# A change to a kernel

A Trainium2 kernel in raw Bass. Each change is traced through the code before it is run; then its result is given, and at the end why.

## The inputs

From the reference program:

~~~python
D_MODEL = 2048
BATCH = 1
SEQ = 512
DEPTH = 1
MEM_LEN = 256
MIX_W = D_MODEL
LRU_W = MIX_W // 4
LRU_BLOCKS = 4
LRU_CONV = 4
LRU_C = 8.0
ML_W = 3 * MIX_W // 8
ML_HEADS = 4
ML_DH = ML_W // ML_HEADS
ML_QKV_BLOCK = 4
ML_CONV = 4
ML_CHUNK = 128
MO_W = MIX_W - LRU_W - ML_W
MO_HEADS = 6
MO_DH = MO_W // MO_HEADS
MOBA_BLOCK = 256
MOBA_TOPK = 3
MOBA_Q_CHUNK = 16
XA_HEADS = 4
XA_DH = 128
XA_W = XA_HEADS * XA_DH
RMS_EPS = 1e-6
LN_EPS = 1e-5
NEG_INF = -1e30
SPLIT_SIZES = (LRU_W, LRU_W, ML_W, ML_W, ML_W, ML_HEADS, ML_HEADS, MO_W, MO_W, MO_W, MO_W)
IN_COLS = sum(SPLIT_SIZES)
SPLIT_POINTS = tuple(int(v) for v in np.cumsum(SPLIT_SIZES)[:-1])
N_MEM = 256
EPS = 1e-6
NEG = -1e30
POOL_WINDOWS = (2, 4, 8, 16)
POOL_GROUPS = 4
POOL_GW = D_MODEL // 8
POOL_W = POOL_GROUPS * POOL_GW
SWA_CONFIGS = ((128, 1), (512, 4), (2048, 16))
SWA_GROUPS = 3
SWA_HPG = 4
SWA_HEADS = SWA_GROUPS * SWA_HPG
HEAD_DIM = 128
SWA_QKV = SWA_HEADS * HEAD_DIM
BLK = 128
GLA_HEADS = 4
def setup_inputs(seed=0):
    out = dict(first_inputs(seed))
    for name, value in second_inputs(seed + 1).items():
        if name != "x":
            out[name + "_2"] = value
    return out
def setup_inputs(seed=0):
    import zlib
    import numpy as np
    out = dict(_drawn_inputs(seed))
    spreads = {}
    factors = {'lru_ba': 8.0,
     'lru_bx': 8.0,
     'ml_conv_b': 3.846,
     'ml_bi': 8.0,
     'ml_norm_g': 5.972,
     'xa_norm_g': 8.0,
     'mem_norm_g': 8.0,
     'g_mem_2': 8.0,
     'pool_scale_2': 21.849,
     'w_alpha_2': 4.757,
     'b_alpha_2': 8.0,
     'g_gla_2': 8.0,
     'w_br_swa_2': 3.183}
    for name, (base, spread) in spreads.items():
        noise = np.random.default_rng([zlib.crc32(name.encode()), seed]).standard_normal(out[name].shape)
        drawn = base * np.exp(spread * noise) if base else spread * noise
        out[name] = jnp.asarray(drawn.astype(out[name].dtype))
    for name, factor in factors.items():
        out[name] = (out[name] * factor).astype(out[name].dtype)
    return out
~~~

## The kernel

This version passes the check below. Parts that the changes do not touch are left out, as marked.

~~~python
from contextlib import ExitStack
import concourse.bass as bass
from concourse import mybir
ALU = mybir.AluOpType
ACT = mybir.ActivationFunctionType
AX = mybir.AxisListType.X
F32 = mybir.dt.float32
F32R = mybir.dt.float32r
U32 = mybir.dt.uint32
P = 128
T = 512
NT = T // P
D = 2048
# ... lines 14 to 70 left out
class Events:
    def __init__(self, sem, names):
        self.sem, self.names = sem, names.split()
# ... lines 74 to 78 left out
        self.eng, self.sem, self.base, self.n = eng, sem, 0, 0
# ... lines 80 to 87 left out
        self.before = self.base + self.n
# ... lines 89 to 92 left out
def build(nc, a, out, stop=None):
    with ExitStack() as ctx:
        base = (nc.sbuf_base + 63) // 64 * 64
        place = [base]
        def take(size):
            at = place[0]
            place[0] += (size + 63) // 64 * 64
            return at
        def at(name, shape, offset, dt=F32):
            return nc.alloc_sbuf_tensor_at(name, shape, dt, offset=offset)
        def keep(name, shape, dt=F32):
# ... lines 104 to 106 left out
            return at(name, shape, take(n), dt)
        class Region:
            def __init__(self, *stretches):
                self.stretches = [list(s) for s in stretches]
            def __call__(self, name, shape, dt=F32):
# ... lines 112 to 115 left out
                for s in self.stretches:
                    if s[0] + n <= s[1]:
                        s[0] += n
                        return at(name, shape, s[0] - n, dt)
# ... lines 120 to 123 left out
        ht_hi = at("ht_hi", [P, KT, T], ht_hi_at, F32R)
        ht_lo = at("ht_lo", [P, KT, T], ht_lo_at, F32R)
# ... lines 126 to 129 left out
        xy = at("xy", [P, KT, T], xy_at)
        kv1_at = take(8192)
        k1, v1 = at("k1", [P, 4, M], kv1_at), at("v1", [P, 4, 2, P], kv1_at + 4096)
        kv2_at = take(8192)
        k2, v2 = at("k2", [P, 4, M], kv2_at), at("v2", [P, 4, 2, P], kv2_at + 4096)
# ... lines 135 to 148 left out
            return ctx.enter_context(nc.psum_tensor(name, [P, 512], F32))
        proj = [psum("proj0"), psum("proj1")]
        S = [psum(f"s{i}") for i in range(4)]
        TB = [psum("t0"), psum("t1")]
        def sem(name):
            return ctx.enter_context(nc.semaphore(name))
        raw_ready = [sem(f"raw_ready{i}") for i in range(RING)]
        mem_half_ready = sem("mem_half_ready")
        hi_done, lo_done, half_done = sem("hi_done"), sem("lo_done"), sem("half_done")
        part_done = sem("part_done")
        bank_free = [sem("bank_free0"), sem("bank_free1")]
        ht_ready, yh_ready = sem("ht_ready"), sem("yh_ready")
        dve_chain, act_chain = sem("dve_chain"), sem("act_chain")
        dve_phase, act_phase = sem("dve_phase"), sem("act_phase")
        norms_in, params_in, consts_built = sem("norms_in"), sem("params_in"), sem("consts_built")
        mem_in = [[sem(f"mem{x}_in{c}") for c in range(4)] for x in range(2)]
        x_in, weights_in = [sem(f"x_in{t}") for t in range(NT)], sem("weights_in")
        spilled, out_done = sem("spilled"), sem("out_done")
        tile_in = [sem("tile_in0"), sem("tile_in1")]
        def events(name, names):
            return Events(sem(name), names)
        x_spill = nc.dram_tensor("x_spill", (KT, P, T), F32, kind="Internal").ap()
        x3_spill = nc.dram_tensor("x3_spill", (T, D), F32, kind="Internal").ap()
        def wait(eng, ev, name, task=0):
            eng.wait_ge(ev.sem, ev.value(name, task))
        pro = Region((m_at, m_end))
        mem_tok = pro("mem_tok", [P, 4, D])
        x_t = at("x_t", [P, KT, T], m_at)
        stack = [pro(f"stack{i}", [P, P]) for i in range(3)]
        lru_wa, lru_wx = pro("lru_wa", [P, 4, P]), pro("lru_wx", [P, 4, P])
        x_tok = at("x_tok", [P, NT, D], xy_at)
        r_in = small[:, 32:40]
        r_mem, r_x = pro("r_mem", [P, T]), pro("r_x", [P, T])
        mlg_raw, mlg_w = pro("mlg_raw", [P, KT, 8]), pro("mlg_w", [P, KT * 16 + 112], F32R)
        unread = at("unread", [P, D], kv1_at)
        r_diag = at("r_diag", [P, 8, P], kv2_at)
        x_n = [at(f"x_n{i}", [P, T], kv2_at + 4096 + 2048 * i) for i in range(2)]
        lru = Region((m_at, m_at + 32768))
        l_xp = lru("l_xp", [P, 3 + T])
        l_w = lru("l_w", [P, 2, P])
        l_xc, l_tr, l_ti, l_t, l_rd, l_q, l_a, l_s, l_h, l_tz, l_sz = [
            lru(f"l_{n}", [P, T]) for n in "xc tr ti t rd q a s h tz sz".split()]
        ml = Region((m_at, m_at + 27648), (m_at + 32768, m_end))
        mb = Region((m_at + 27648, m_at + 32768))
        m_up, m_uc = ml("m_up", [P, 3 + T]), ml("m_uc", [P, T])
        m_q, m_k = ml("m_q", [P, 4, T]), ml("m_k", [P, 3, T])
        m_h = ml("m_h", [P, NT, 2, ML_DH])
        m_e = [at("m_e0", [P, 1280], xy_at + 10 * 2048), ml("m_e1", [P, 1280])]
        m_bd = mb("m_bd", [P, 3, 3, P])
        m_neg = mb("m_neg", [P, P])
        m_v = ml("m_v", [P, NT, 2, ML_DH + 1])
        m_sm = ml("m_sm", [P, 72])
        m_wd, m_bdmask = at("m_wd", [P, 3, 6, 4], xy_at + 7 * 2048), at("m_bdmask", [P, P], xy_at + 8 * 2048)
        mr = Region((xy_at + 10 * 2048, xy_at + 16 * 2048))
        r_ig, r_f, r_b, r_r = [mr(f"r_{n}", [P, T]) for n in "ig f b r".split()]
        m_g, m_gc = mr("m_g", [P, T]), mr("m_gc", [P, NT, P])
        m_vc = m_uc
        mo = Region((m_at, m_end))
        a_v, a_q, a_k, a_vt, a_z = [mo(f"a_{n}", [P, T]) for n in "v q k vt z".split()]
        a_l, a_pt = mo("a_l", [P, 1280]), mo("a_pt", [P, NT, T])
        a_st = mo("a_st", [P, 12])
        a_strip = mo("a_strip", [P, T])
        nrm = Region((m_at, m_end))
        n_acc, n_sq, n_x0, n_x1, n_rstd, n_t0, n_t1 = [
            nrm(f"n_{n}", [P, T]) for n in "acc sq x0 x1 rstd t0 t1".split()]
        b_q = nrm("b_q", [P, T])
        b_st = [nrm(f"b_st{i}", [P, 12]) for i in range(2)]
        b_l = [nrm("b_l0", [P, 1024]), at("b_l1", [P, 1024], m_at + 8192)]
        b_pt = nrm("b_pt", [P, 1024])
        o_at = m_at + 13 * 2048 + 64
        behind_x3 = Region((o_at, m_end))
        o_hi, o_lo = behind_x3("o_hi", [P, 4, T], F32R), behind_x3("o_lo", [P, 4, T], F32R)
        n_ss = behind_x3("n_ss", [P, 48])
# ... lines 222 to 228 stand in the diff
        g_kkt, g_at, g_mask = [gl(f"g_{n}", [P, NT, P]) for n in "kkt at mask".split()]
        g_keep = gl("g_keep", [P, T // 2])
        g_wh = gl("g_wh", [32, P])
        g_st = gl("g_st", [P, 7, GLA_DV])
        g_z = gl("g_z", [P, 2, T])
        g_o = at("g_o", [P, NT, GLA_DV], gl.stretches[2][0])
        g_kt, g_kk, g_x, g_b, g_e, g_y, g_qt = [gl(f"g_{n}", [P, T]) for n in "kt kk x b e y qt".split()]
        g_lr = gl("g_lr", [32, T])
        g_dec = [small[:, 20:28], small[:, 28:36]]
        g_sq, g_rs = small[:, 36:40], small[:, 44:48]
        mg = Region((m_at + 32768, m_end))
        e_th, e_tmp = [mg("e_th0", [P, T]), mg("e_th1", [P, T])], mg("e_tmp", [P, T])
        yh = at("yh", [P, 8, T], m_at, F32R)
        yl = at("yl", [P, 8, T], m_at + 16384, F32R)
        y_f = at("y_f", [P, 8, T], m_at + 16384)
        sw = Region((m_at + 8192, m_at + 16384), (m_at + 24576, m_end), (kv1_at, kv1_at + 8192))
        w_l, w_pt = sw("w_l", [P, 1920]), sw("w_pt", [P, 2, T])
        w_vt = sw("w_vt", [P, 3, T])
        w_fwd, w_bwd = sw("w_fwd", [P, P]), sw("w_bwd", [P, P])
        w_v, w_q, w_k, w_z = [sw(f"w_{n}", [P, T]) for n in "v q k z".split()]
        w_strip4, w_strip16 = sw("w_strip4", [P, P]), sw("w_strip16", [P, P])
        w_strip1 = sw("w_strip1", [P, M])
        w_st, w_sel, w_spread = sw("w_st", [P, 96]), sw("w_sel", [P, 64]), sw("w_spread", [P, 96])
        w_near, w_far, w_nat = w_st[:, 0:8], w_st[:, 8:24], w_st[:, 24:40]
        w_wt, w_den, w_a, w_ac = w_st[:, 40:52], w_st[:, 52:64], w_st[:, 64:76], w_st[:, 76:84]
        w_top, w_mod4, w_part8 = w_st[:, 84:88], w_st[:, 88:92], w_st[:, 92:96]
        po = Region((m_at + 32768, m_end), (kv1_at, kv1_at + 8192), (kv2_at, kv2_at + 8192))
        p_w = at("p_w", [P, 4, 2, 2, P], kv1_at)
        po.stretches.pop(1)
        p_u = [po(f"p_u{i}", [P, 16 + T]) for i in range(2)]
        p_s = [po(f"p_s{i}", [P, 16 + T]) for i in range(2)]
        p_p = [po(f"p_p{i}", [P, T]) for i in range(2)]
        p_z, p_rc = po("p_z", [P, T]), po("p_rc", [P, 4, 16])
        mm = Region((m_at + 32768, m_end), (kv1_at, kv1_at + 8192))
        c_q, c_z0, c_z1 = [mm(f"c_{n}", [P, T]) for n in "q z0 z1".split()]
        c_z = [c_z0, c_z1]
        c_st = mm("c_st", [P, 12])
        c_l = at("c_l", [P, 1024], kv1_at)
        c_pt = at("c_pt", [P, 2, T], kv1_at + 4096)
        x3t = at("x3t", [P, NT, D], m_at)
        g_row = at("g_row", [P, D], m_at + 32768)
        y_tok = at("y_tok", [P, NT, D], xy_at)
        y_ss, y_v, y_r = small[:, 20:36], small[:, 36:40], small[:, 44:48]
        r_x3, r_h2 = small[:, 40:44], small[:, 44:48]
        w1, w2 = a["w_in"][0], a["w_in_2"][0]
        x_r = small[:, 38:42]
        HT_X, HT_Y, HT_X1, HT_U, HT_H2, HT_MERGED = range(0, 6 * KT, KT)
        Z_X1 = 1
        YH_XA, YH_GLA, YH_SWA, YH_MEM, YH_POOL, YH_END = 0, 4, 12, 16, 20, 28
        A_MO, A_XA, A_MEM = 0, 6, 10
        def ready(n):
            return not isinstance(n, int) or n > 0
        def classes(t):
            return t.rearrange("p (i c b) -> p b c i", c=4, b=4)
        def need(eng, s, n):
            if ready(n):
                eng.wait_ge(s, n)
        att_s, att_l, att_e, att_p, att_c = [sem(f"att_{n}") for n in
                                             "scores logits exps probs_t probs_copied".split()]
        att_o, att_ok, att_y, att_vt, att_vc = [sem(f"att_{n}") for n in
                                                        "out out_kept y v_t v_copied".split()]
        att_k, att_rc, att_w = [sem(f"att_{n}") for n in "k sums_inverted weighted".split()]
        norm_sum, norm_root, norm_t, norm_hi = [sem(f"norm_{n}") for n in "sum root t hi".split()]
        norm_sq, norm_acc = sem("norm_sq"), sem("norm_acc")
        par_pe, par_dve = sem("par_pe"), sem("par_dve")
        mem_t = [sem("mem_t0"), sem("mem_t1")]
        mem_hi, mem_ready = sem("mem_hi"), [sem("mem_ready0"), sem("mem_ready1")]
        in_ss, in_root, in_rec, in_diag, r_rows, r_mem_kept = [sem(f"in_{n}") for n in "ss root rec diag rows mem_kept".split()]
        r_x_kept, k1_kept = sem("in_x_kept"), sem("k1_kept")
        xt_pe, xt_x = sem("xt_pe"), sem("xt_x")
        lru_pe, lru_act, lru_dve = events("lru_pe", "gates"), events("lru_act", "z i t root"), \
            events("lru_dve", "xc s y")
        mlg_in, mlg_hi, mlg_ready, mlg_done = [sem(f"mlg_{n}") for n in "in hi ready done".split()]
        mlg_pe, mlg_act, mlg_dve = events("mlg_pe", "gates g"), events("mlg_act", "ln rows gc"), \
            events("mlg_dve", "rows")
        ml_pe = events("ml_pe", "qk0 v0 qk1 v1 qk2 la0 lb0 v2 o0 la1 o1 sa0 sb0 sc0 lb1 num0 o2 sa1 sb1 sc1 num1 "
                       "y0 y1 y2")
        ml_act = events("ml_act", "th0 q0 th1 vt0 q1 th2 vt1 q2 o0 f0 d0 vt2 o1 f1 d1 o2 z0 z1 root z2")
        ml_dve = events("ml_dve", "uc0 k0 v0 uc1 k1 v1 uc2 k2 v2 ot0 ot1 ea0 eb0 ec0 h0 ot2 ea1 eb1 ec1 h1 hn y")
        gla_pe = events("gla_pe", "kk at kv o ot")
        gla_wh, gla_zp, gla_ln, gla_bc, gla_ex = [sem(f"gla_{n}") for n in "wh zp ln bc ex".split()]
        gla_act = events("gla_act", "z0 z1 sq root hi0 hi1")
        gla_kkt_done, gla_qt = sem("gla_kkt_done"), sem("gla_qt")
        gla_dve = events("gla_dve", "kt kk at st o")
        gla_yd = events("gla_yd", "y0 y1")
# ... lines 314 to 320 stand in the diff
        swa_act = events("swa_act", "e2 w z n0 n1 n2 n3 c0 c1 c2 c3")
        mem_act = events("mem_act", "z")
        moz_act = events("moz_act", "z")
        merge_th = [sem("merge_th0"), sem("merge_th1")]
        pool_pe, pool_act, pool_dve = events("pool_pe", "mix"), events("pool_act", "z0 hi0 z1 hi1"), \
            events("pool_dve", "p y0 y1")
        ml_gate, ml_conv, ml_var = events("ml_gate", "rows"), sem("ml_conv"), sem("ml_var")
        yh_f, yh_hi = [sem(n) for n in "yh_f yh_hi".split()]
        merged_done, lru_c, lru_lam = sem("merged_done"), sem("lru_c"), sem("lru_lam")
        n_x = [n_x0, n_x1]
        gate_rows, gate_sel = xy[:, 9, :], small[:, 40:48]
        m_hf = m_h[:].rearrange("p c h d -> p (c h d)")
        ML_AT = (0, 512, 1024, 896)
        def m_ew(hh, kt, t, n=1):
            at0 = ML_AT[kt] + (t - kt) * P
            return m_e[hh][:, at0:at0 + n * P]
        def m_out(hh, t):
            return S[2 * hh + t // 2][:, t % 2 * 256:t % 2 * 256 + ML_DH + 1]
        m_hr = m_h[:].rearrange("p c h d -> p c (h d)")
        m_mv = m_sm[:, 32:48].rearrange("p (k s) -> p k s", s=2)
        y2_pe, y2_act, y2_dve = sem("y2_pe"), sem("y2_act"), sem("y2_dve")
        fin_ss, fin_root, fin_rstd, fin_out = sem("fin_ss"), sem("fin_root"), sem("fin_rstd"), sem("fin_out")
        x3_in, x3_scaled, g_row_in = sem("x3_in"), sem("x3_scaled"), sem("g_row_in")
        NPAR_DMA = sum(len(x) for x in STACKS[1:]) + 2
        CONSTS = 7 + len(MO_SLOPES) + len(SWA_SLOPES)
        BANKS = [S, [proj[0], proj[1], TB[0], TB[1]]]
        VB = [[TB[0], TB[1], proj[0], proj[1]], S]
        MEM_V, MEM_K, X_BANK = [proj, S[0:2]], [TB, S[2:4]], [proj[0], proj[1], TB[0], TB[1]]
        OUT_PARTS = [(t, c, c + n) for t, n in enumerate((1024, 1024, 1024, T)) for c in range(0, D, n)]
        def th(b, j):
            return 4 * b + j + 1
        def gla_kv(c):
            bank = (S[1], S[2], S[3], TB[1])[2 * (c % 2) + c // 4]
            x = (c // 2) % 2
            return bank[:, x * GLA_DV:(x + 1) * GLA_DV]
        named = {"mix_norm_g": a["mix_norm_g"][0], "xa_norm_g": a["xa_norm_g"][0],
                 "mem_norm_g": a["mem_norm_g"][0], "final_norm_g": a["final_norm_g"],
                 "g_pre": a["g_pre_2"][0], "g_post": a["g_post_2"][0], "g_mem": a["g_mem_2"][0],
                 "lru_conv_w": a["lru_conv_w"][0].rearrange("j c -> (j c)"), "lru_conv_b": a["lru_conv_b"][0],
                 "lru_ba": a["lru_ba"][0], "lru_bx": a["lru_bx"][0], "lru_lambda": a["lru_lambda"][0],
                 "ml_conv_w": a["ml_conv_w"][0].rearrange("j c -> (j c)"), "ml_conv_b": a["ml_conv_b"][0],
                 "ml_norm_g": a["ml_norm_g"][0], "pool_scale": a["pool_scale_2"][0],
                 "b_alpha": a["b_alpha_2"][0], "g_gla": a["g_gla_2"][0],
                 "b_merge": a["b_merge_2"][0].rearrange("b c -> (b c)")}
        def stack_rows(eng, s, part=slice(None)):
            rows, r = [], 0
            for name, n in STACKS[s]:
                rows.append((name, r, n))
                r += n
            for name, r, n in rows[part]:
                eng.dma_start(stack[s][r:r + n, :], named[name].rearrange("(k p) -> k p", p=P)).then_inc(
                    params_in if s else norms_in, 16)
        block = ctx.enter_context(nc.Block())
        @block.sync
        def _(sp):
            def half(b, j, src, n=P, ks=8, off=0, s=None):
                slot = j % RING
                if s is None:
                    need(sp, lo_done, th(b, j) - RING)
                dst = raw[:, slot, :].rearrange("p (k n) -> p k n", n=P)[:, off:off + ks, 0:n]
                sp.dma_start(dst, src.rearrange("(k p) n -> p k n", p=P)).then_inc(
                    raw_ready[slot] if s is None else s, 16)
            def unit(b, j, w, c):
                half(b, j, w[0:1024, bass.ds(c, P)])
                half(b, j + 1, w[1024:2048, bass.ds(c, P)])
            def loop(name, count, per, body):
                with sp.Fori(1, count + 1) as i:
                    body(H4[name] + (i - 1) * (per // RING), i - 1)
            wkv = [a["xa_wkv"][0], a["w_mem_kv_2"][0]]
            def mem_rows(x, c):
                cc = slice(512 * c, 512 * c + 512)
                sp.dma_start(mem_tok[:, 2 * x:2 * x + 2, cc], a["mem_2" if x else "mem"][0][:, cc].rearrange(
                    "(t p) n -> p t n", p=P)).then_inc(mem_in[x][c], 16)
# ... lines 394 to 542 left out
        def _(pe):
# ... lines 544 to 938 left out
            def x2_rows(g):
                pe.wait_ge(bank_free[0], Q2["xwo"] + 2 * g + 2)
                pe.wait_ge(bank_free[1], Q2["xwo"] + 2 * g + 2)
                for t in range(NT):
                    if g:
                        pe.wait_ge(x3_kept, 4 * g - 3 + t)
# ... lines 945 to 972 left out
            for t in range(2):
                pe.wait_ge(x3_kept, 13 + t)
                v_rows(1, t, range(4))
            pe.wait_ge(x3_kept, 16)
# ... lines 977 to 1234 left out
        def _(act):
# ... lines 1236 to 1258 left out
            act.activation(unread[:, 0:1], ones[:, 0:1], ACT.Square)
# ... lines 1260 to 1267 left out
            def in_square(n):
# ... lines 1269 to 1277 left out
                act.activation(unread[:], src, ACT.Square, accum_out=r_in[:, n:n + 1]).then_inc(in_ss, 1)
# ... lines 1279 to 1323 left out
            def squares(src, dst, n, gain=1.0, added=None):
                need(act, norm_acc, n if added is None else added)
                act.activation(dst, src, ACT.Square, scale=gain).then_inc(norm_sq, 1)
# ... lines 1327 to 1491 left out
            def exps(n, st, l, geo, masked):
                offs = [sum(g[1] for g in geo[:t]) * P for t in range(NT)]
                for t, (b0, nb) in enumerate(geo):
                    act.wait_ge(att_l, n * 4 + t + 1)
                    lt = l[:, offs[t]:offs[t] + nb * P]
                    act.activation(lt, lt if masked else S[t][:, 0:nb * P], ACT.Exp, bias=st[:, t:t + 1],
                                   accum_out=st[:, 4 + t:5 + t]).then_inc(att_e, 1)
# ... lines 1499 to 1564 left out
                for k in ks:
                    act.activation(ht_hi[:, k, :], xy[:, k, :], ACT.Copy, scale=col("xa_norm_g", k)).then_inc(norm_hi, 1)
            i = KT // 2 - 1
            wout_iter(i + H4["wout"], i + Q2["wout"], i, False, us=(0,))
            ahead(i + H4["wout"], 2)
            unit_in(i + H4["wout"], 2)
            x1_highs(range(8))
            ahead(H4["xq"], 0, 1)
            act.wait_ge(bank_free[1], i + Q2["wout"] + 1)
            x1_highs(range(8, 12))
            squares(xy[:, KT - 1, :], n_sq[:], Z_X1 + KT - 1)
            x1_highs(range(12, KT))
            ahead(H4["xq"], 1, 1)
            nt = {"rstd": n_rstd, "t": [n_t0, n_t1]}
            def xa_query(h):
                unit_in(H4["xq"], 2 * h + 1)
                act.wait_ge(att_s, 4 * (A_XA + h))
                act.activation(b_q[:], proj[h % 2][:], ACT.Copy, scale=HEAD_SCALE).then_inc(bank_free[h % 2], 1)
            def xa_exps(h, ts=range(NT)):
                st = b_st[h % 2]
                for t in ts:
                    act.wait_ge(att_l, (A_XA + h) * 4 + 2 * (t // 2) + 2)
                    act.activation(b_l[h % 2][:, t * M:(t + 1) * M], S[XA_SCORES[h][t // 2]][:, t % 2 * M:t % 2 * M + M],
                                   ACT.Exp, bias=st[:, t:t + 1], scale=x_r[:, t:t + 1], accum_out=st[:, 4 + t:5 + t]
                                   ).then_inc(att_e, 1)
            def xa_copies(h, ts):
                for t in ts:
                    act.wait_ge(att_p, (A_XA + h) * 4 + t + 1)
                    act.activation(b_pt[:, t * M:(t + 1) * M], TB[t % 2][:, 0:M], ACT.Copy).then_inc(att_c, 1)
            def xa_high(h):
                act.wait_ge(att_o, A_XA + h + 1)
                act.activation(o_hi[:, h, :], S[XA_OUT[h]][:], ACT.Copy).then_inc(yh_hi, 1)
            def xa_weighted(h):
                weighted(A_XA + h, b_st[h % 2], b_l[h % 2], FULL)
            xa_query(0)
            ahead(H4["xq"], 2)
            act.wait_ge(norm_sum, 1)
            act.activation(x_r, TB[1][:, 0:16].rearrange("p (t c) -> p t c", c=4)[:, :, 0], ACT.Sqrt, scale=1.0 / D,
                           bias=eps_rms).then_inc(norm_root, 1)
            act.dma_start(gf_row[:], a["final_norm_g"].rearrange("(o d) -> o d", o=1).to_broadcast([P, D])).then_inc(gf_in, 16)
            xa_query(1)
            ahead(H4["xq"], 4)
            xa_exps(0)
            xa_weighted(0)
            xa_exps(1)
            xa_weighted(1)
            xa_copies(0, (0, 1))
            xa_query(2)
            xa_copies(0, (2, 3))
            xa_high(0)
            ahead(H4["xq"], 6)
            xa_exps(2)
            xa_weighted(2)
            xa_copies(1, (0, 1))
            xa_query(3)
            xa_copies(1, (2, 3))
            xa_exps(3, (0, 1))
            xa_high(1)
            xa_copies(2, (0, 1))
            xa_exps(3, (2, 3))
            xa_copies(2, (2, 3))
            xa_weighted(3)
            xa_copies(3, (0, 1))
            xa_high(2)
            xa_copies(3, (2, 3))
            xa_high(3)
            act.dma_start(lr_raw[:], w2[:, C_GLR:C_GLR + 16].rearrange("(k p) n -> p k n", p=P)).then_inc(lr_in, 16)
            def x2_square(g, t):
                act.wait_ge(x2_t, 4 * g + t + 1)
                need(act, x2_sq, 4 * g + t)
                act.activation(n_t0[:], S[t][:], ACT.Square, accum_out=n_ss[:, 4 * t + g:4 * t + g + 1]).then_inc(x2_sq, 1)
            def x3_square(g, t):
# ... lines 1637 to 1646 stand in the diff
                elif n == KT - 1:
                    ahead(H4["gv"], 0, 1)
                elif n == KT:
                    ahead(H4["gv"], 1, 1)
                g, s = (n - 5) // 4, (n - 5) % 4
                if n >= 5 and s < 2:
                    x2_square(g, 2 * s)
                    x2_square(g, 2 * s + 1)
                elif n >= 5:
                    x3_square(g, 2 * s - 4)
                    x3_square(g, 2 * s - 3)
                    if s == 2:
                        x3_store(g)
                if n < KT:
                    act.wait_ge(bank_free[n % 2], Q2["xwo"] + n // 2 + 1)
                    act.activation(ht_hi[:, n, :], xy[:, n, :], ACT.Copy, scale=col("g_pre", n)).then_inc(norm_hi, 1)
            for t in range(NT):
                x2_square(3, t)
            for t in range(NT):
                x3_square(3, t)
            x3_store(3)
            act.wait_ge(x2_ms, 1)
            act.activation(small[:, 40:48], small[:, 40:48], ACT.Sqrt).then_inc(x2_root, 1)
            act.wait_ge(lr_in, 16)
            act.activation(lr_w[:, 0:KT * 32].rearrange("p (k n) -> p k n", n=32)[:, :, 0:16], lr_raw[:], ACT.Copy
                           ).then_inc(lr_hi, 1)
# ... lines 1673 to 1678 stand in the diff
            def v_kept(blk):
                for t in range(2):
                    act.wait_ge(gv_done, 4 * blk + t + 1)
                    act.activation(g_vt[:, t, blk * T:blk * T + T], VB[blk][t][:], ACT.Copy, scale=r_h2[:, t:t + 1]
                                   ).then_inc(gv_act, 1)
            for k in range(KT):
                ahead(H4["gv"], k + 2, 1)
                if k == KT - 2:
                    v_kept(0)
# ... lines 1688 to 1694 stand in the diff
                    unit_in(b, j + 1)
                    need(act, bank_free[1], q)
                    act.activation(e_th[t % 2][:], proj[0][:], ACT.Tanh, scale=0.5,
                                   bias=par[:, bass.ds(n + PARAM["b_merge"] + branch * KT, 1)]
                                   ).then_inc(bank_free[0], 1)
                def four(i, last=False):
                    b = i * 3 + b0
                    for t in range(4):
                        if t < 3 or not last:
                            ahead(b, 2 + 3 * t, 3)
                            gate(b, 2 + 3 * t, i * 4 + q0 + t, i * 4 + (t + 1), t + 1)
                if "first" in parts:
                    gate(b0, 0, q0, 0, 0)
                if "rest" in parts:
                    with act.Fori(0, 3) as i:
                        four(i)
                    four(3, True)
                    ahead(b0 + 9, 11, 1)
            def gla_highs(i):
                for x in range(2):
                    wait(act, gla_yd, f"y{x}", i)
                    act.activation(yh[:, 2 * i + x, :], y_f[:, 2 * i + x, :], ACT.Copy).then_inc(gla_act.sem, 1)
            def gla_gate(i, x):
                unit_in(H4["gla"] + 2 * i, 5 + 2 * x)
                act.activation(g_z[:, x, :], proj[x][:], ACT.Tanh, scale=0.5).then_inc(gla_act.sem, 1)
            def gla_root(i):
                wait(act, gla_pe, "o", i)
                for p2 in range(4):
                    o = (S[0], TB[0])[p2 // 2][:, (p2 % 2) * 256:(p2 % 2) * 256 + 256]
                    ins = act.activation(y_f[:, 2 * i + 1, 0:256], o, ACT.Square, accum_out=g_sq[:, p2:p2 + 1])
                    if p2 < 3:
                        link(ins)
                ins.then_inc(gla_act.sem, 1)
                wait(act, gla_act, "sq", i)
                act.activation(g_rs, g_sq, ACT.Sqrt, scale=1.0 / GLA_DV, bias=eps_rms).then_inc(gla_act.sem, 1)
            def gla_kkt(i):
                wait(act, gla_pe, "kk", i)
                act.activation(g_kkt[:], TB[0][:].rearrange("p (c n) -> p c n", n=P), ACT.Copy).then_inc(gla_kkt_done, 1)
            def gla_logs(i):
                act.wait_ge(gla_zp, i + 1)
                link(act.activation(g_x[:], S[3][:], ACT.Identity, bias=col("b_alpha", i)))
                if i < GLA_HEADS - 1:
                    wh_load(i + 1)
                link(act.activation(g_e[:], g_x[:], ACT.Abs))
                link(act.activation(g_e[:], g_e[:], ACT.Exp, scale=-1.0))
                act.activation(g_e[:], g_e[:], ACT.Ln, bias=ones[:, 0:1]).then_inc(gla_ln, 1)
            def gla_exps(i):
                act.wait_ge(gla_bc, i + 1)
                link.inc(act.activation(g_e[:], g_b[:], ACT.Exp, scale=1.0 / 16))
                link.inc(act.activation(g_y[:], g_b[:], ACT.Exp, scale=-1.0 / 16))
                link.inc(act.activation(g_x[:], g_x[:], ACT.Exp, scale=1.0 / 16))
                act.activation(g_dec[i % 2], g_b[:].rearrange("p (c n) -> p c n", n=64)[:, :, 63], ACT.Exp,
                               scale=1.0 / 16).then_inc(gla_ex, 1)
            for i in range(GLA_HEADS):
                last = i == GLA_HEADS - 1
                b = H4["gla"] + 2 * i
                if i:
                    ahead(b, 0)
                    gla_gate(i - 1, 1)
                    unit_in(b, 1)
                    ahead(b, 2)
                    gla_root(i - 1)
                    unit_in(b, 3)
                    ahead(b, 4)
                    gla_highs(i - 1)
                else:
                    ahead(b, 2)
                    gla_logs(0)
                    gla_exps(0)
                    ahead(b, 4)
                if last:
                    gla_kkt(i)
                    gla_gate(i, 0)
# ... lines 1768 to 1787 left out
            def swa_exps(i, g):
                for t in range(NT):
# ... lines 1790 to 1798 left out
                    ins = act.activation(lt, lt, ACT.Exp, bias=top, accum_out=den)
# ... lines 1800 to 1937 left out
            act.dma_start(x3t[:], x3_spill.rearrange("(t p) d -> p t d", p=P)).then_inc(x3_in, 16)
            act.dma_start(g_row[:], a["g_post_2"][0:1, :].to_broadcast([P, D])).then_inc(g_row_in, 16)
            def y2_squares(fb, t):
# ... lines 1941 to 1947 left out
                act.activation(dist[:], BANKS[fb % 2][t][:], ACT.Square, accum_out=y_ss[:, 4 * t + fb:4 * t + fb + 1]
# ... lines 1949 to 1970 left out
        def _(dve):
# ... lines 1972 to 2313 left out
                    dve.wait_ge(norm_hi, ht0 + k + 1)
                    hi = ht_hi[:, k, :].bitcast(F32)
                    if scale is None:
                        ins = dve.tensor_tensor(ht_lo[:, k, :], x[:, k, :], hi, SUB)
                    else:
                        ins = dve.scalar_tensor_tensor(ht_lo[:, k, :], x[:, k, :], scale, hi, MUL, SUB)
                    ins.then_inc(ht_ready, 1)
            lows(xy, HT_Y, None, range(8))
            moba_gate(MO_HEADS - 1)
            lows(xy, HT_Y, None, range(8, KT - 1))
            moba_y(MO_HEADS - 1)
            lows(xy, HT_Y, None, range(KT - 1, KT))
            dve.wait_ge(ht_ready, HT_Y + KT)
            phase_end()
            dve.memset(n_acc[:], 0.0).then_inc(norm_acc, 1)
            def x1_tile(b, i, u):
                n = i * 2 + u
                unit_in(b, 2 * u + 1)
                dve.wait_ge(tile_in[u], i * 16 + 16)
                dve.tensor_tensor(xy[:, n, :], proj[u][:], n_x[u][:], ADD).then_inc(bank_free[u], 1)
            def x1_sum(n):
                dve.wait_ge(norm_sq, n + 1)
                dve.wait_ge(norm_acc, n + Z_X1)
                dve.tensor_tensor(n_acc[:], n_acc[:], n_sq[:], ADD).then_inc(norm_acc, 1)
            def x1_lows(ks):
                for k in ks:
                    dve.wait_ge(norm_hi, HT_X1 + k + 1)
                    dve.scalar_tensor_tensor(ht_lo[:, k, :], xy[:, k, :], col("xa_norm_g", k), ht_hi[:, k, :].bitcast(F32),
                                             MUL, SUB).then_inc(ht_ready, 1)
            with dve.Fori(0, KT // 2 - 1) as i:
                for u in range(2):
                    x1_tile(i + H4["wout"], i, u)
                    x1_sum(i * 2 + u)
            i = KT // 2 - 1
            x1_tile(i + H4["wout"], i, 0)
            x1_sum(KT - 2)
            x1_lows(range(8))
            x1_tile(i + H4["wout"], i, 1)
            x1_lows(range(8, 12))
            x1_sum(KT - 1)
            x1_lows(range(12, KT))
            dve.wait_ge(norm_root, 1)
            link(dve.reciprocal(x_r, x_r))
            def rounded(y, hi, lo, y_from):
                dve.wait_ge(yh_hi, y_from)
                dve.tensor_tensor(lo, y, hi.bitcast(F32), SUB).then_inc(yh_ready, 1)
            def xa_logits(h):
                st = b_st[h % 2]
                for x in range(2):
                    dve.wait_ge(att_s, (A_XA + h) * 4 + 2 * x + 2)
                    two = S[XA_SCORES[h][x]][:].rearrange("p (t n) -> p t n", n=M)
                    link(dve.tensor_reduce(st[:, 2 * x:2 * x + 2], two, AX, MAX, negate=True))
                    dve.tensor_tensor(st[:, 2 * x:2 * x + 2], st[:, 2 * x:2 * x + 2], x_r[:, 2 * x:2 * x + 2], MUL
                                      ).then_inc(att_l, 2)
            def xa_inverted(h):
                inverted(A_XA + h, b_st[h % 2])
            def xa_low(h):
                rounded(S[XA_OUT[h]][:], o_hi[:, h, :], o_lo[:, h, :], h + 1)
            xa_logits(0)
            xa_inverted(0)
            xa_logits(1)
            xa_inverted(1)
            xa_low(0)
            xa_logits(2)
            xa_inverted(2)
            xa_logits(3)
            xa_low(1)
            xa_inverted(3)
            xa_low(2)
            xa_low(3)
            dve.sem_inc(att_ok, XA_HEADS)
            dve.sem_inc(yh_f, XA_HEADS)
            link.inc(dve.memset(lr_w[:, KT * 32:].bitcast(F32), 0.0))
# ... lines 2387 to 2396 stand in the diff
                                         MUL, SUB).then_inc(ht_ready, 1)
            for n in range(KT):
                g, s = (n - 5) // 4, (n - 5) % 4
                if n >= 5 and s < 2:
                    x3_rows(g, 2 * s)
                    x3_rows(g, 2 * s + 1)
                if n % 2:
                    unit_in(H4["xwo"], n // 2)
                else:
                    dve.wait_ge(part_done, n // 2 + 1)
                dve.tensor_tensor(xy[:, n, :], proj[n % 2][:], xy[:, n, :], ADD).then_inc(bank_free[n % 2], 1)
                if n:
                    u_low(n - 1)
            for t in range(NT):
                x3_rows(3, t)
            u_low(KT - 1)
            dve.wait_ge(x2_sq3, 16)
            ms = small[:, 40:48]
            link(dve.tensor_reduce(ms, n_ss[:, 0:32].rearrange("p (t g) -> p t g", g=4), AX, ADD))
            link(dve.tensor_scalar(ms, ms, 1.0 / D, None, MUL))
            link(dve.tensor_scalar(r_x3, r_x3, RMS_EPS, None, ADD))
            dve.scalar_tensor_tensor(r_h2, r_x3, RMS_EPS, r_h2, MUL, ADD).then_inc(x2_ms, 1)
            dve.wait_ge(x2_root, 1)
            link(dve.reciprocal(ms, ms))
            for t in range(NT):
                dve.tensor_scalar(n_diag[:, t, :], ident[:], r_h2[:, t:t + 1], None, MUL).then_inc(h2_diag, 1)
            dve.wait_ge(lr_hi, 1)
            hi16 = lr_w[:, 0:KT * 32].rearrange("p (k n) -> p k n", n=32)
            dve.tensor_tensor(hi16[:, :, 16:32], lr_raw[:], hi16[:, :, 0:16].bitcast(F32), SUB).then_inc(lr_ready, 1)
            gm = g_mask[:, 0, :]
            link(dve.tensor_scalar(gm, dist[:, T - P:T], 0.0, None, ALU.is_ge))
            link(dve.memset(g_mask[0:64, 0, 64:P], 0.0))
            for c in range(1, 4):
                link.inc(dve.tensor_copy(g_mask[:, c, :], gm))
            link.inc(dve.memset(g_at[:], 0.0))
            link(dve.memset(g_keep[:], 1.0))
            link(dve.memset(g_keep[:].rearrange("p (c n) -> p c n", n=64)[:, :, 0:1], 0.0))
            def v_kept(blk):
                for t in range(2, NT):
                    if blk == 1 and t == NT - 1:
                        unit_in(H4["gv"], KT - 1)
                    else:
                        dve.wait_ge(gv_done, 4 * blk + t + 1)
                    dve.tensor_scalar(g_vt[:, t, blk * T:blk * T + T], VB[blk][t][:], r_h2[:, t:t + 1], None, MUL
                                      ).then_inc(gv_dve if blk else bank_free[t - 2], 1)
            dve.wait_ge(r_kept, 1)
            t = [n_t0, n_t1]
            for k in range(KT):
                if k == KT - 2:
                    v_kept(0)
                dve.wait_ge(half_done, th(H4["gv"], k))
                if k >= 2:
                    dve.wait_ge(ht_ready, HT_H2 + k - 1)
                dve.scalar_tensor_tensor(t[k % 2][:], xy[:, k, :], col("g_pre", k), n_rstd[:], MUL, MUL).then_inc(norm_t, 1)
                if k:
                    low(t, KT, HT_H2, k - 1)
            low(t, KT, HT_H2, KT - 1)
            v_kept(1)
            dve.wait_ge(glr_done, 1)
            dve.tensor_copy(g_lr[:], TB[1][0:32, :]).then_inc(glr_kept, 1)
            def gla_gate(i, x):
                wait(dve, gla_act, f"z{x}", i)
                link(dve.scalar_tensor_tensor(g_z[:, x, :], g_z[:, x, :], 1.0, proj[x][:], ADD, MUL))
                dve.sem_inc(bank_free[x], 1)
            def gla_state(i):
                wait(dve, gla_pe, "kv", i)
                for c in range(7):
                    src = gla_kv(c)
                    if c == 0:
                        link(dve.tensor_copy(g_st[:, 0, :], src))
                    else:
                        ins = dve.scalar_tensor_tensor(g_st[:, c, :], g_st[:, c - 1, :], g_dec[i % 2][:, c:c + 1], src, MUL, ADD)
                        if c < 6:
                            link(ins)
                ins.then_inc(gla_dve.sem, 1)
            def gla_y(i):
                wait(dve, gla_act, "root", i)
                link(dve.reciprocal(g_rs, g_rs))
                link(dve.tensor_scalar(g_rs, g_rs, 0.5, None, MUL))
                for p2 in range(4):
                    o = (S[0], TB[0])[p2 // 2][:, (p2 % 2) * 256:(p2 % 2) * 256 + 256]
                    ins = dve.tensor_scalar(g_o[:, p2, :], o, g_rs[:, p2:p2 + 1], None, MUL)
                    if p2 < 3:
                        link.inc(ins)
                ins.then_inc(gla_dve.sem, 1)
            def gla_tiles(i):
                wait(dve, gla_pe, "ot", i)
                for x in range(2):
                    dve.scalar_tensor_tensor(y_f[:, 2 * i + x, :], S[1 + x][:], col("g_gla", 2 * i + x), g_z[:, x, :],
                                             MUL, MUL).then_inc(gla_yd.sem, 1)
                for x in range(2):
                    wait(dve, gla_act, f"hi{x}", i)
                    y = y_f[:, 2 * i + x, :]
                    dve.tensor_tensor(yl[:, 2 * i + x, :], y, yh[:, 2 * i + x, :].bitcast(F32), SUB).then_inc(yh_ready, 1)
            def gla_decay(i):
                dve.wait_ge(gla_ln, i + 1)
                link(dve.scalar_tensor_tensor(g_x[:], g_x[:], 0.0, g_e[:], MIN, SUB))
                for h in range(2):
                    tt = slice(h * 256, h * 256 + 256)
                    link.inc(dve.tensor_tensor_scan(g_b[:, tt], g_keep[:], g_x[:, tt], 0.0, MUL, ADD))
                dve.wait_ge(dve_chain, link.base + link.n)
                b8 = g_b[:].rearrange("p (c n) -> p c n", n=64)
                dve.tensor_tensor(g_x[:].rearrange("p (c n) -> p c n", n=64), b8[:, :, 63:64].to_broadcast([P, 8, 64]),
                                  b8, SUB).then_inc(gla_bc, 1)
            gla_decay(0)
            for i in range(GLA_HEADS):
# ... lines 2503 to 2528 left out
                wait(dve, gla_pe, "at", i)
# ... lines 2530 to 2811 left out
~~~

## The check

Each version is built for the chip and then run in the instruction-level simulator with its race detector on. The run must end, and the outputs must be finite and agree with the reference within bounds. A version can fail by a data race, a semaphore race, a deadlock, NaN or inf, wrong values, a read of memory that it has not written, or a refusal by the build. The simulator fills memory that was never written with NaN and refuses most reads of bytes that still belong to an earlier tile. The race detector takes semaphore waits and drains, with what follows from them, as order. Queue order serves between TensorE's matmuls and transposes, except in the row-tile case below; on another engine it does not order a compute instruction's write after an earlier compute instruction's read, whatever the distance. It also counts as data races, when nothing orders them, two engines on one PSUM bank and 32-partition quadrant, reads included; two matmuls from different row tiles of one tiling mode into one bank and quadrant; and two Pool instructions in which different Q7 cores both read or both write the same 16 partitions, the cores being counted from each operand's start partition. A wait on an engine's compute instruction covers its earlier compute instructions. Most reads of SBUF or PSUM bytes last written under another tensor's name are refused, padding included.

## Change 1, to the kernel above

~~~diff
--- before.py
+++ after.py
@@ -222,7 +222,7 @@
         gf_row = at("gf_row", [P, D], m_at)
         lr_at = m_at + 7 * 2048
         lr_raw, lr_w = at("lr_raw", [P, KT, 16], lr_at), at("lr_w", [P, KT * 32 + 96], lr_at + 1024, F32R)
-        x3u = at("x3u", [P, NT, T], lr_at + 4096 + 64)
+        x3u = [at("x3u0", [P, NT, T], kv1_at), at("x3u1", [P, NT, T], lr_at + 4096 + 64)]
         n_diag = at("n_diag", [P, NT, P], o_at)
         g_vt = at("g_vt", [P, NT, GLA_HEADS * GLA_DV], xy_at)
         gl = Region((kv1_at, kv1_at + 8192), (m_at + 32768, m_end), (xy_at + 16384, xy_at + 32768))
@@ -314,7 +314,8 @@
         lr_in, lr_hi, lr_ready, glr_done, glr_kept = [sem(n) for n in "lr_in lr_hi lr_ready glr_done glr_kept".split()]
         gv_done, gv_act, gv_dve = sem("gv_done"), sem("gv_act"), sem("gv_dve")
         gf_in, x2_t, x2_sq, x2_sq3 = [sem(n) for n in "gf_in x2_t x2_sq x2_sq3".split()]
-        x3_kept, x3_out, x2_ms, x2_root = [sem(n) for n in "x3_kept x3_out x2_ms x2_root".split()]
+        x3_kept, x2_ms, x2_root = [sem(n) for n in "x3_kept x2_ms x2_root".split()]
+        x3_out = [sem("x3_out0"), sem("x3_out1")]
         h2_diag, r_pe, r_kept = [sem(n) for n in "h2_diag r_pe r_kept".split()]
         swa_pe = events("swa_pe", "s00 s01 s02 s03 s1 s2 natural back p0 p1 p2 p3 o")
         swa_dve = events("swa_dve", "l00 l01 l02 l03 l1 l2 spread top shares shared back")
@@ -1637,10 +1638,10 @@
                 act.wait_ge(x3_kept, 4 * g + t + 1)
                 need(act, x2_sq3, 4 * g + t)
                 k = 16 + 4 * t + g
-                act.activation(n_t1[:], x3u[:, t, :], ACT.Square, accum_out=n_ss[:, k:k + 1]).then_inc(x2_sq3, 1)
+                act.activation(n_t1[:], x3u[g % 2][:, t, :], ACT.Square, accum_out=n_ss[:, k:k + 1]).then_inc(x2_sq3, 1)
             def x3_store(g):
                 act.wait_ge(x3_kept, 4 * g + 4)
-                act.dma_start(x3_spill[:, g * T:g * T + T].rearrange("(t p) d -> p t d", p=P), x3u[:]).then_inc(x3_out, 16)
+                act.dma_start(x3_spill[:, g * T:g * T + T].rearrange("(t p) d -> p t d", p=P), x3u[g % 2][:]).then_inc(x3_out[g % 2], 16)
             for n in range(KT + 1):
                 if n % 2 == 0 and n < KT:
                     ahead(H4["xwo"], n // 2, 1)
@@ -1673,6 +1674,7 @@
             def wh_load(i):
                 for r in range(2):
                     act.dma_start(g_wh[16 * r:16 * r + 16, :], a["w_alpha_2"][0][:, i * P:(i + 1) * P]).then_inc(gla_wh, 16)
+            act.wait_ge(x3_out[0], 32)
             wh_load(0)
             act.wait_ge(r_pe, 1)
             act.activation(n_rstd[:], S[3][:], ACT.Copy).then_inc(r_kept, 1)
@@ -1688,7 +1690,7 @@
                 act.wait_ge(norm_t, KT + k + 1)
                 act.activation(ht_hi[:, k, :], nt["t"][k % 2][:], ACT.Copy).then_inc(norm_hi, 1)
             v_kept(1)
-            act.wait_ge(x3_out, 64)
+            act.wait_ge(x3_out[1], 32)
             def merge(name, branch, parts=("first", "rest")):
                 b0, q0 = H4[name], Q2[name]
                 def gate(b, j, q, n, t):
@@ -2387,10 +2389,10 @@
             dve.wait_ge(gf_in, 16)
             def x3_rows(g, t):
                 dve.wait_ge(x2_sq, 4 * g + t + 1)
-                if g and t == 0:
-                    dve.wait_ge(x3_out, 16 * g)
-                    dve.wait_ge(x2_sq3, 4 * g)
-                dve.tensor_tensor(x3u[:, t, :], S[t][:], gf_row[:, g * T:g * T + T], MUL).then_inc(x3_kept, 1)
+                if g > 1 and t == 0:
+                    dve.wait_ge(x3_out[g % 2], 16 * (g // 2))
+                    dve.wait_ge(x2_sq3, 4 * g - 4)
+                dve.tensor_tensor(x3u[g % 2][:, t, :], S[t][:], gf_row[:, g * T:g * T + T], MUL).then_inc(x3_kept, 1)
             def u_low(k):
                 dve.wait_ge(norm_hi, HT_U + k + 1)
                 dve.scalar_tensor_tensor(ht_lo[:, k, :], xy[:, k, :], col("g_pre", k), ht_hi[:, k, :].bitcast(F32),
~~~

### Trace

1. Hunks in order.
 - Hunk 1: `x3u` becomes two tensors of [P, NT, T]: `x3u0` at `kv1_at`, and `x3u1` at the old address `lr_at + 4096 + 64`.
 - Hunk 2: `x3_out` becomes two semaphores.
 - Hunk 3: the ACT square and the ACT-issued store pick `x3u[g % 2]`; the store increments `x3_out[g % 2]`.
 - Hunk 4: ACT gains `act.wait_ge(x3_out[0], 32)` before `wh_load(0)`.
 - Hunk 5: the later ACT wait, after `v_kept(1)`, is now `x3_out[1]` at 32 instead of 64 on one semaphore.
 - Hunk 6: the DVE guard in `x3_rows` runs for g > 1 only, with `x3_out[g % 2]` at `16 * (g // 2)` and `x2_sq3` at `4 * g - 4`.

2. Space for hunk 1. One buffer takes 4 * 512 * 4 = 8192 bytes per partition, and `kv1_at = take(8192)` gives exactly that. `x3u1` starts at m_at + 14336 + 4160 = m_at + 18496 and ends at m_at + 26688. `o_at` is m_at + 13 * 2048 + 64 = m_at + 26688, so it stops where `n_diag` and `o_hi` begin, as before.

3. Who used kv1 before `x3u0`? `k1` and `v1` are read by PE for the cross attention. Could DVE's first `x3_rows(0, 0)` overwrite them early? It waits `x2_sq` >= 1, which comes from `x2_square` on ACT, which waits `x2_t` >= 1. That count stands for the transposes of `x2_rows` on TensorE, which wait for the banks of products that need the attention outputs `o_hi`/`o_lo`, and so follow the reads of `k1` and `v1`. A wait on an engine's compute instruction covers its earlier compute instructions. The PE lines themselves are partly left out, but the data dependence fixes the order. `unread` at the same address belongs to the prologue.

4. Buffer reuse under hunk 6, by hand.
 - g = 0 writes `x3u0` and g = 1 writes `x3u1`, without a guard.
 - g = 2 writes `x3u0` after `x3_out[0]` >= 16, which only store 0 can meet, since store 2 itself waits for `x3_kept` >= 12. It also waits `x2_sq3` >= 4, the four squares of g = 0.
 - g = 3 waits `x3_out[1]` >= 16 (store 1) and `x2_sq3` >= 8 (squares of g = 0 and 1).

 Each pair of slots is protected against both ACT and the DMA.

5. Could the guard hang? Store 0 is issued at n = 7 on ACT (s = 2, g = 0); DVE's g = 2 rows come at n = 13. Store 1 is issued at n = 11, and DVE's g = 3 rows come after its loop. Stores come well ahead of their waits, so no cycle appears. The final counts are 32 on each semaphore, from two DMAs of 16, which agrees with hunks 4 and 5.

6. First readers. `x3_square` waits `x3_kept` >= 4 * g + t + 1, and `x3_store` waits 4 * g + 4, so every byte of the chosen buffer is written under its own name first. Engine and memory are legal: SBUF written by VectorE from PSUM and SBUF, read by ScalarE and DMA.

7. Who takes kv1 after `x3u0`? `gl` starts with stretch (kv1_at, kv1_at + 8192). Its allocations in order:
 - `g_kkt` at bytes 0 to 2048.
 - `g_at` at 2048 to 4096.
 - `g_mask` at 4096 to 6144.
 - `g_keep`, 256 fp32, at 6144 to 7168.
 - `g_wh`, 128 fp32, at 7168 to 7680.

 All five now overlie `x3u0`. Each first write needs order after store 2, the last DMA that reads `x3u0`, whose completion is `x3_out[0]` reaching 32.

8. `g_wh` is written by the DMA in `wh_load(0)`, issued by ACT right after `act.wait_ge(x3_out[0], 32)`. That write is closed. `g_kkt` is written by ACT's `gla_kkt`, later on the same queue, so it is closed by the same line.

9. `g_mask`, `g_at` and `g_keep` are written by DVE: `link(dve.tensor_scalar(gm, dist[:, T - P:T], 0.0, None, ALU.is_ge))`, `dve.memset(g_at[:], 0.0)`, `dve.memset(g_keep[:], 1.0)`. What does DVE wait on before these?
 - `x2_sq3` >= 16: ACT's squares, not the store.
 - `x2_root` >= 1: ACT's square root, issued before hunk 4's wait.
 - `lr_hi` >= 1: ACT's copy of `lr_raw`, also issued before hunk 4's wait.
 - `x3_out[1]` >= 16 in `x3_rows(3, 0)`: store 1, the other buffer.
 - `x3_out[0]` >= 16 in `x3_rows(2, 0)`: store 0 only.

 The first DVE wait that could carry the new ACT wait is `dve.wait_ge(r_kept, 1)`, since `r_kept` is raised by ACT after it. That line stands after all the mask, `g_at` and `g_keep` writes.

10. Might ACT's own order cover the store? ACT issues store 2 at n = 15, before the square root and `lr_hi`. But an issued DMA is not a finished one: the Trainium skill's DMA Bandwidth & Descriptors page gives the completion semaphore as the ordering a kernel author has. `lr_hi` shows only that the store was issued. So the DMA's read of `x3u0` at bytes 2048 to 7168 and DVE's writes of the same bytes have no order. Unseen code cannot wait on the changed name as one semaphore, because `x3_out` is now a list; the printed DVE stretch between `x3_rows(2, 0)` and the writes holds no such wait.

11. Remaining place: `x3u1` bytes are overwritten by `y_f` and `yl` from m_at + 16384. ACT's first scratch write there is in `gla_root`, after hunk 5's `act.wait_ge(x3_out[1], 32)`, and DVE's `gla_tiles` follow that ACT work. This closes, since store 3 brings the count to 32.

12. Weighing. Reuse between groups, counts and space hold. The one open pair is store 2's DMA read of `x3u0` against DVE's building of `g_mask`, `g_at` and `g_keep`. It lacks order on every schedule, so a detector that takes only waits and drains as order should report it even where the store happens to end in time. Wrong values or a refused read would need the store to be late, so they rank below. The forecast is a data race in SBUF.

Verdict before the run: it fails with a data race (chance of passing: 4 in 100).

### Result

The version failed with a data race.

~~~text
RaceCondition: Single-core race (core 0)
WRITE(g_mask_148) without proper synchronization with prior op READ(x3u0_142) that updates x3_out0 to 32, but this WRITE only waited on x3_out0 >= 16. The prior op is SDMA packets on HWDGE queue of Activation (qActDynamicHW) engines 0,1,2,3,4,5,6,7,8,9,10,11,12,13,14,15 (#35 on engine 0).
Prior Instruction I-15384 : ACT DMACopy wait:S[x3_kept]>=12 out=[dt.float32@x3_spill_set+1024:[[2048, 128], [262144, 4], [1, 512]]] in=[dt.float32@x3u0_142_set:[[2048, 128], [512, 4], [1, 512]]] queue=qActDynamicHW mode=Copy oob_is_err=True cce_op=AluOpType.bypass single_packet=False ant_dge_precooked=True  update:S[x3_out0]+=16
Current Instruction I-18567 : DVE TensorScalarPtr out=[dt.float32@g_mask_148_set:[[512, 128], [1, 128]]] in=[dt.float32@dist_59_set+384:[[512, 128], [1, 128]], 0] op0=AluOpType.is_ge reverse0=False op1=AluOpType.bypass reverse1=False apply_transpose=False is_tensor_scalar_addr=False is_scalar_tensor_tensor=False is_tensor_tensor_scan=False negate_second_output=False  update:S[dve_chain]++1
~~~

## Trying a fix

Steps 9 and 10 found this fault: I-15384 is store 2 reading `x3u0`, which brings `x3_out0` to 32, while I-18567 is DVE's first `g_mask` write, behind only the 16 from `x3_rows(2, 0)`. DVE needs the wait for 32 before building the masks.

~~~diff
--- before.py
+++ after.py
@@ -2426,4 +2426,5 @@
             hi16 = lr_w[:, 0:KT * 32].rearrange("p (k n) -> p k n", n=32)
             dve.tensor_tensor(hi16[:, :, 16:32], lr_raw[:], hi16[:, :, 0:16].bitcast(F32), SUB).then_inc(lr_ready, 1)
+            dve.wait_ge(x3_out[0], 32)
             gm = g_mask[:, 0, :]
             link(dve.tensor_scalar(gm, dist[:, T - P:T], 0.0, None, ALU.is_ge))
~~~

The new wait stands before the `g_mask`, `g_at` and `g_keep` writes, so one line closes all three overlaps. Only stores 0 and 2 raise `x3_out[0]`, to exactly 32, and store 2 needs just `x3_kept` >= 12, which DVE raised earlier, so no cycle forms. ACT's own wait still covers `g_wh` and `g_kkt`. The remaining risk is a left-out reader of `k1` or `v1`, or a second race that this one hid. Chance of passing: 93 in 100.

The patched version passed the check.

The run confirms that one wait orders the three DVE buffers after store 2; the patched version was not run on a chip. It cures the fault and keeps both halves of `x3u`, giving up only the overlap of store 2 with DVE's mask building. "needs just" is too narrow: on ACT's queue store 2 also follows every earlier ACT wait, up to those of `x3_square(2, 1)`. These too are met without the new wait.

## Why change 1 failed

The rule is that of the Trainium skill's DMA Bandwidth & Descriptors page: the full completion count orders later work after a DMA; its issue alone orders no later compute. Before the change the mask lines were safe because the single `x3u` lay at `lr_at + 4096 + 64`, outside the kv1 bytes.

On a chip. The order is missing there too: a store still reading would put mask values in `x3_spill`. Whether it is late enough was not run.

The trace in hindsight. Steps 7, 9 and 10 decided it: the overlay of kv1, DVE's waits one by one, and issue against completion. The recount agrees: 14336 + 4160 = 18496, plus 8192 = 26688 = `o_at`; `g_mask` at bytes 4096 to 6144, `g_keep` to 7168, `g_wh` to 7680; store 0 at n = 7, store 1 at n = 11, the g = 2 rows from n = 13, store 2 at n = 15. Step 3 rested on left-out TensorE lines for the reads of `k1` and `v1`; the patched version's pass settles that doubt for the simulator, along with steps 5 and 11.

To carry over. When a buffer that a DMA reads is moved onto bytes a later phase reuses, list every tensor over those bytes and check that each engine making a first write has itself waited, directly or through another engine's later increment, for the last DMA's full count.
